# A change to a kernel

A Trainium2 kernel in Tile. Each change is traced through the code before it is run; then its result is given, and at the end why.

## The inputs

From the reference program:

~~~python
D_MODEL = 1024
BATCH = 1
SEQ = 1024
DEPTH = 1
EPS = 1e-6
SC_WIDTH = 1024
SC_CONV_WIDTH = 3
SSM_D_INNER = 1024
SSM_HEADDIM = 64
SSM_HEADS = SSM_D_INNER // SSM_HEADDIM
SSM_GROUPS = 4
SSM_HPG = SSM_HEADS // SSM_GROUPS
SSM_STATE = 128
SSM_CONV_WIDTH = 4
SSM_CHUNK = 128
SSM_CONV_DIM = SSM_D_INNER + 2 * SSM_GROUPS * SSM_STATE
GLA_HEADS = 4
GLA_KEY_DIM = D_MODEL // 2
GLA_VAL_DIM = D_MODEL
GLA_HEAD_K = GLA_KEY_DIM // GLA_HEADS
GLA_HEAD_V = GLA_VAL_DIM // GLA_HEADS
GLA_GATE_RANK = 16
GLA_GATE_NORMALIZER = 16.0
GLA_CHUNK = 64
N_BRANCHES = 3
D_FF = 4 * D_MODEL
SPLIT_SIZES = (
    SC_WIDTH, SC_WIDTH, SC_WIDTH,
    SSM_D_INNER, SSM_CONV_DIM, SSM_HEADS,
    GLA_KEY_DIM, GLA_KEY_DIM, GLA_VAL_DIM, GLA_VAL_DIM, GLA_GATE_RANK,
    N_BRANCHES * D_MODEL,
)
IN_WIDTH = 12320
kernel_name = "hybrid_conv_ssd_gla_block"
_drawn_inputs = setup_inputs
def setup_inputs(seed: int = 0) -> dict:
    key = jax.random.key(seed)
    ks = jax.random.split(key, 24)
    f32 = jnp.float32
    def nrm(k, shape, scale):
        return jax.random.normal(k, shape, f32) * scale
    dt0 = jnp.exp(jax.random.uniform(ks[7], (DEPTH, SSM_HEADS), f32, math.log(1e-3), math.log(1e-1)))
    return {
        "x": nrm(ks[0], (BATCH, SEQ, D_MODEL), 1.0),
        "norm_mix_w": 1.0 + nrm(ks[1], (DEPTH, D_MODEL), 0.02),
        "w_in": nrm(ks[2], (DEPTH, D_MODEL, IN_WIDTH), D_MODEL ** -0.5),
        "conv_a_w": nrm(ks[3], (DEPTH, SC_CONV_WIDTH, SC_WIDTH), SC_CONV_WIDTH ** -0.5),
        "w_out_a": nrm(ks[4], (DEPTH, SC_WIDTH, D_MODEL), SC_WIDTH ** -0.5),
        "ssm_conv_w": nrm(ks[5], (DEPTH, SSM_CONV_WIDTH, SSM_CONV_DIM), SSM_CONV_WIDTH ** -0.5),
        "ssm_conv_b": nrm(ks[6], (DEPTH, SSM_CONV_DIM), 0.02),
        "ssm_dt_bias": dt0 + jnp.log(-jnp.expm1(-dt0)),
        "ssm_a_log": jnp.log(jax.random.uniform(ks[8], (DEPTH, SSM_HEADS), f32, 1.0, 16.0)),
        "ssm_d": 1.0 + nrm(ks[9], (DEPTH, SSM_HEADS), 0.1),
        "ssm_norm_w": 1.0 + nrm(ks[10], (DEPTH, SSM_D_INNER), 0.02),
        "w_out_ssm": nrm(ks[11], (DEPTH, SSM_D_INNER, D_MODEL), SSM_D_INNER ** -0.5),
        "gla_w_gk2": nrm(ks[12], (DEPTH, GLA_GATE_RANK, GLA_KEY_DIM), GLA_GATE_RANK ** -0.5),
        "gla_b_gk": nrm(ks[13], (DEPTH, GLA_KEY_DIM), 0.1),
        "gla_norm_w": 1.0 + nrm(ks[14], (DEPTH, GLA_HEAD_V), 0.02),
        "w_out_gla": nrm(ks[15], (DEPTH, GLA_VAL_DIM, D_MODEL), GLA_VAL_DIM ** -0.5),
        "w_o": nrm(ks[16], (DEPTH, D_MODEL, D_MODEL), D_MODEL ** -0.5),
        "norm_mlp_w": 1.0 + nrm(ks[17], (DEPTH, D_MODEL), 0.02),
        "w_mlp_up": nrm(ks[18], (DEPTH, D_MODEL, D_FF), D_MODEL ** -0.5),
        "w_mlp_down": nrm(ks[19], (DEPTH, D_FF, D_MODEL), D_FF ** -0.5),
        "norm_f_w": 1.0 + nrm(ks[20], (D_MODEL,), 0.02),
    }
def setup_inputs(seed=0):
    import zlib
    import numpy as np
    out = dict(_drawn_inputs(seed))
    spreads = {}
    factors = {'ssm_conv_b': 4.13,
     'ssm_norm_w': 6.615,
     'gla_b_gk': 4.717,
     'gla_norm_w': 8.0,
     'norm_mlp_w': 3.618,
     'norm_f_w': 2.96}
    for name, (base, spread) in spreads.items():
        noise = np.random.default_rng([zlib.crc32(name.encode()), seed]).standard_normal(out[name].shape)
        drawn = base * np.exp(spread * noise) if base else spread * noise
        out[name] = __import__('jax').numpy.asarray(drawn.astype(out[name].dtype))
    for name, factor in factors.items():
        out[name] = (out[name] * factor).astype(out[name].dtype)
    return out
~~~

## The kernel

This version passes the check below. Parts that the changes do not touch are left out, as marked.

~~~python
from contextlib import ExitStack
import numpy as np
import concourse.bass as bass
import concourse.tile as tile
from concourse import mybir
from concourse._compat import with_exitstack
F32 = mybir.dt.float32
F32R = mybir.dt.float32r
U32 = mybir.dt.uint32
AF = mybir.ActivationFunctionType
ALU = mybir.AluOpType
PSUM = bass.MemoryType.PSUM
DRAM = bass.MemoryType.DRAM
P = 128
D = 1024
T = 1024
KT = D // P
H = 512
EPS = 1e-6
N_FF = 32
XS, BM, CM, QQ, KK, GATE0 = 0, 8, 12, 16, 20, 24
N_PLAIN = 6
PAIR_A, PAIR_AB, PAIR_GATE, PAIR_Z, PAIR_G = 0, 8, 12, 21, 25
C_NMIX, C_CA, C_CS, C_CB, C_D, C_SN, C_GB, C_GN, C_NM, C_NF, C_DTB, C_ALOG = (
    0, 8, 32, 96, 112, 120, 128, 132, 134, 142, 150, 151)
N_COLS = 152
@with_exitstack
def hybrid_block_kernel(ctx: ExitStack, tc: tile.TileContext, xT, w_in, w_v, w_pair, w_gk2, w_small, w_out, w_o,
                        w_up, w_dn, cols, ident, causal, place, outT):
    nc = tc.nc
    V, S, G, PE = nc.vector, nc.scalar, nc.gpsimd, nc.tensor
    const = ctx.enter_context(tc.tile_pool(name="const", bufs=1))
    dram = ctx.enter_context(tc.tile_pool(name="dram", bufs=1, space=DRAM))
    wp = ctx.enter_context(tc.tile_pool(name="wp", bufs=1))
    psums = ExitStack()
    psg = psums.enter_context(tc.tile_pool(name="psg", bufs=4, space=PSUM))
    pss = psums.enter_context(tc.tile_pool(name="pss", bufs=4, space=PSUM))
    uid = [0]
    def nm(s):
        uid[0] += 1
        return f"{s}_{uid[0]}"
    def small_psum():
        return pss.tile([P, H], F32, tag="s", name=nm("ps"))
    col = const.tile([P, N_COLS], F32, name="col")
    nc.sync.dma_start(col, cols)
    def c1(i):
        return col[:, i : i + 1]
    def load_w(src):
        raw = wp.tile([P, H], F32, tag="wf", name=nm("wf"), bufs=7)
        nc.sync.dma_start(raw, src)
        return raw
    def new_w():
        return wp.tile([P, H], F32, tag="wf", name=nm("wt"), bufs=7)
    def split_w(raw, pool=None):
        hi = wp.tile([P, H], F32R, tag="wh", name=nm("wh"), bufs=4)
        S.copy(hi, raw)
        lo = (pool or wp).tile([P, H], F32R, tag="wl", name=nm("wl"), bufs=1 if pool else 3)
        V.tensor_sub(lo, raw, hi.bitcast(F32))
        return hi, lo
    banks = [psg]
    def bank():
        return banks[0].tile([P, H], F32, tag="g", name=nm("pg"))
    def hs(h):
        return slice(h * H, (h + 1) * H)
    def kc(t, k):
        return t[:, k * P : (k + 1) * P]
    def gemm(src, a_hi, a_lo, order=range(KT), halves=None, new=None):
        w = halves or [split_w(load_w(src[i])) for i in range(2)]
        ps = [(new or bank)() for _ in range(2)]
        for n, k in enumerate(order):
            hi, lo = (kc(t, k % 4) for t in w[k // 4])
            for x, a, first, last in ((hi, a_hi, True, False), (hi, a_lo, False, False), (lo, a_hi, False, True)):
                for h in range(2):
                    PE.matmul(ps[h], lhsT=x, rhs=a[k][:, hs(h)], start=(n == 0 and first),
                              stop=(n == len(order) - 1 and last))
        return ps
    def strassen(src, ops, cc):
        def product(ps, w, op, start):
            hi, lo = split_w(w)
            for k in range(4):
                a_hi, a_lo = op[k]
                for n, (x, a) in enumerate(((hi, a_hi), (hi, a_lo), (lo, a_hi))):
                    PE.matmul(ps, lhsT=kc(x, k), rhs=a, start=(start and k == 0 and n == 0), stop=(k == 3 and n == 2),
                              skip_group_check=True)
        a11, a12, s4, a22, s1, n2, s3 = ops
        b11, b12, b21, b22 = (load_w(src[i]) for i in range(4))
        t1, t2 = new_w(), new_w()
        p1, p3 = bank(), bank()
        m1, w7, u4 = (cc.tile([P, H], F32, tag=n, name=nm(n), bufs=2) for n in ("m1", "w7", "u4"))
        product(p1, b11, a11, True)
        V.tensor_sub(t1, b12, b11)
        S.copy(m1, p1)
        V.tensor_sub(b12, b22, b12)
        product(p3, b12, s3, True)
        yield
        V.tensor_sub(t2, t1, b22)
        p2, p4 = bank(), bank()
        product(p2, t2, n2, True)
        V.tensor_tensor(m1, p2, m1, ALU.add)
        V.tensor_tensor(w7, p3, m1, ALU.add)
        product(p4, t1, s1, True)
        product(p1, b21, a12, False)
        V.tensor_add(b21, b21, t2)
        V.tensor_tensor(u4, p4, w7, ALU.add)
        yield
        product(p3, b21, a22, True)
        product(p4, b22, s4, False)
        V.tensor_tensor(w7, p3, w7, ALU.add)
        V.tensor_tensor(m1, p4, m1, ALU.add)
        yield p1, m1, w7, u4
    def split(src, hi, lo, scale=None):
        if scale is None:
            S.copy(hi, src)
            V.tensor_sub(lo, src, hi.bitcast(F32))
        else:
            S.activation(hi, src, AF.Copy, scale=scale)
            V.scalar_tensor_tensor(lo, src, scale, hi.bitcast(F32), ALU.mult, ALU.subtract)
    def a_sums(fa, fb, s1, n2, s3, s4, new, sa=None, sb=None):
        t = new()
        V.tensor_sub(t, fa[:, hs(0)], fa[:, hs(1)])
# ... lines 121 to 137 left out
    rbc = const.tile([P, T], F32, name="rbc")
    onesd = const.tile([P, P], F32, name="onesd")
    G.memset(onesd, 1.0 / D)
    ones256 = const.tile([P, P], F32, name="ones256")
    G.memset(ones256, 1.0 / 256.0)
    epsc = const.tile([P, 1], F32, name="epsc")
    G.memset(epsc, EPS)
    ms_d = dram.tile([4, T], F32, name="ms_d")
    rs_d = dram.tile([4, T], F32, name="rs_d")
    yr_d = {b: dram.tile([KT, P, T], F32, name=f"yr_d{b}") for b in (0, 2)}
    y_d = [dram.tile([KT, P, T], F32, name=f"y_d{b}") for b in range(3)]
    g_d = dram.tile([3 * KT, 2, P, H], F32, name="g_d")
    acum_d = dram.tile([16, T], F32, name="acum_d")
    ea_d = dram.tile([16, T], F32, name="ea_d")
    ap = ctx.enter_context(tc.tile_pool(name="ap", bufs=1))
    def parts(pool, tag):
        return ([pool.tile([P, T], F32R, tag=f"{tag}h{k}", name=nm(f"{tag}h")) for k in range(KT)],
                [pool.tile([P, T], F32R, tag=f"{tag}l{k}", name=nm(f"{tag}l")) for k in range(KT)])
    xh, xl = parts(ap, "a")
    def mean_rows(ps, ones, t):
        for h in range(2):
            PE.matmul(ps[32 * h : 32 * h + 32], lhsT=ones[:, 0:32], rhs=t[:, hs(h)], start=True, stop=True)
    stage = ExitStack()
    pp = stage.enter_context(tc.tile_pool(name="pp", bufs=1, side="right"))
    def wide(name):
        return pp.tile([P, T], F32, tag="w", name=nm(name), bufs=2)
    mw = ExitStack()
    mc = mw.enter_context(tc.tile_pool(name="mc", bufs=1))
    sp = mw.enter_context(tc.tile_pool(name="sp", bufs=1))
    p0s = ExitStack()
    p0 = p0s.enter_context(tc.tile_pool(name="p0", bufs=1, side="right"))
    x0 = [p0.tile([P, T], F32, name=f"x0_{k}") for k in range(KT)]
    wsm = sp.tile([P, KT, 32], F32, tag="st", name="wsm", bufs=2)
    ps = small_psum()
    ready = const.tile([P, 1], F32, name="ready")
    S.activation(ready, epsc, AF.Exp)
    for _ in range(8):
# ... lines 175 to 183 left out
    for k in range(KT):
        sq = sp.tile([P, T], F32, tag="ce" if k % 4 else "mt", name=nm("sq"), bufs=3)
# ... lines 186 to 193 left out
    for h, ps in enumerate((ps, small_psum())):
        for n, sq in enumerate(sums):
            PE.matmul(ps, lhsT=onesd, rhs=sq[:, hs(h)], start=(n == 0), stop=(n == 1))
        S.activation(rbc[:, hs(h)], ps, AF.Sqrt, bias=epsc)
        V.reciprocal(rbc[:, hs(h)], rbc[:, hs(h)])
    def plain_proj(src, out, new=None, **kw):
        ps = gemm(src, xh, xl, new=new, **kw)
        for h in range(2):
            V.tensor_tensor(out[:, hs(h)], ps[h], rbc[:, hs(h)], ALU.mult)
    def in_proj(j, out, func=AF.Copy, scale=1.0):
        ps = gemm(w_in[j], xh, xl)
        for h in range(2):
            S.activation(out[:, hs(h)], ps[h], func, scale=scale)
        return ps
    idn = mc.tile([P, P], F32, name="idn")
    nc.sync.dma_start(idn, ident)
    cmask = mc.tile([P, P], U32, name="cmask")
    nc.sync.dma_start(cmask, causal.bitcast(U32))
    wgk = mc.tile([P, H], F32R, name="wgk")
# ... lines 213 to 215 left out
    gkx = mc.tile([P, T], F32R, name="gkx")
    G.memset(gkx.bitcast(F32), 0.0)
    gmask = mc.tile([P, H], F32, name="gmask")
    G.memset(gmask, 1.0)
    G.memset(gmask.rearrange("p (n l) -> p n l", l=P)[:, :, 0:1], 0.0)
    def sums(out, src):
        for h in range(2):
            V.tensor_tensor_scan(out[:, hs(h)], gmask, src[:, hs(h)], 0.0, ALU.mult, ALU.add)
    dtT = mc.tile([P, KT, 16], F32, name="dtT")
    weT = mc.tile([P, KT, 16], F32, name="weT")
    acT = mc.tile([P, KT, 16], F32, name="acT")
    decs = mc.tile([P, KT, 16], F32, name="decs")
    def late(tag, n=T):
        return lp.tile([P, n], F32, tag=tag, name=nm(tag))
    def ch(t, c):
        return t[:, c * P : (c + 1) * P]
    def dt_part(raw):
        for r in (32, 64, 96):
            S.copy(gkx[r : r + 16], raw[r : r + 16])
        gkl = sp.tile([P, T], F32R, tag="ce", name="gkl", bufs=3)
        V.tensor_sub(gkl[64:80], raw[64:80], gkx[64:80].bitcast(F32))
        S.copy(gkx[64:80], gkl[64:80].bitcast(F32))
        raw = raw[0:16]
        V.tensor_scalar(raw, raw, col[0:16, C_DTB : C_DTB + 1], None, ALU.add)
        al = col[0:16, C_ALOG : C_ALOG + 1].broadcast_to([16, P])
        ps = small_psum()
# ... lines 242 to 244 left out
        tmp = sp.tile([P, KT, KT, 16], F32, tag="mt", name="dt_tmp", bufs=3)
# ... lines 246 to 251 left out
        S.activation(e, e, AF.Exp, scale=-1.0)
        V.tensor_scalar(u, e, 1.0, None, ALU.add)
        S.activation(lu, u, AF.Ln)
        S.activation(iu, lu, AF.Exp, scale=-1.0)
# ... lines 256 to 262 left out
    def dt_sums(ad):
        ps = small_psum()
# ... lines 265 to 268 left out
        S.activation(decs, tot, AF.Exp, scale=256.0)
# ... lines 270 to 272 left out
        rows = [sp.tile([P, T], F32, tag="mt", name=nm("rows"), bufs=3)[0:16] for _ in range(2)]
# ... lines 274 to 282 left out
    def conv_rest(j, pre, out):
        cw = C_CS + 4 * j
        for i in range(1, 4):
            V.scalar_tensor_tensor(out[:, i:T], pre[:, 0 : T - i], c1(cw + 3 - i), out[:, i:T], ALU.mult, ALU.add)
        S.activation(pre, out, AF.Tanh)
        V.scalar_tensor_tensor(out, pre, 1.0, out, ALU.add, ALU.mult)
    def conv4(j, out):
        pre = wide("pre")
        src = in_proj(j, pre)
        cw = C_CS + 4 * j
        for h in range(2):
            S.activation(out[:, hs(h)], src[h], AF.Identity, scale=c1(cw + 3), bias=c1(C_CB + j))
        conv_rest(j, pre, out)
    def conv4_plain(j, pre, out):
        cw = C_CS + 4 * j
        S.activation(out, pre, AF.Identity, scale=c1(cw + 3), bias=c1(C_CB + j))
        conv_rest(j, pre, out)
    def bc_tiles():
        return [sp.tile([P, T], F32, tag=f"a{2 + i}", name=nm("bT")) for i in range(2)]
    def ssd_group(g, bT, cT, xs):
        cb = sp.tile([P, KT, P], F32, tag="b0", name=nm("cb"))
        btok = sp.tile([P, KT, P], F32, tag="b1", name=nm("btok"))
        xdt = lp.tile([P, KT, 256], F32, tag="c0", name=nm("xdt"))
        xwe = lp.tile([P, KT, 256], F32, tag="c1", name=nm("xwe"))
# ... lines 307 to 330 left out
        for q in range(4):
# ... lines 332 to 338 left out
            for i in range(2):
# ... lines 340 to 345 left out
                else:
                    tmp = sp.tile([P, 256], F32, tag="tmp", name=nm("tmp"), bufs=2)
# ... lines 348 to 350 left out
        for t in range(2):
            mts = []
            eb = sp.tile([P, T], F32, tag="ce", name=nm("eb"), bufs=3)
            for r in range(2):
                hd = 4 * g + 2 * t + r
                nc.sync.dma_start(eb[64 * r : 64 * r + 64], ea_d[hd : hd + 1, :].broadcast_to([64, T]))
                bc = sp.tile([P, T], F32, tag="bc", name=nm("bc"), bufs=2)
                nc.sync.dma_start(bc, acum_d[hd : hd + 1, :].broadcast_to([P, T]))
                mt = sp.tile([P, KT, P], F32, tag="mt", name=nm("mt"), bufs=3)
# ... lines 360 to 382 left out
    def gla_head(hd):
        def t4r(tag, bufs, name):
            return (lp if tag in "qk" else sp).tile([P, T], F32R, tag=tag, name=nm(name), bufs=bufs)
# ... lines 386 to 389 left out
        e, m, gc = (sp.tile([P, T], F32, tag="mt", name=nm(n), bufs=3) for n in ("e", "m", "gc"))
# ... lines 391 to 395 left out
        S.activation(e, e, AF.Exp, scale=-1.0)
        S.activation(e, e, AF.Ln, bias=1.0)
        V.tensor_sub(m, m, e)
        sums(gc, m)
        def blk(t):
            return t.rearrange("p (b l) -> p b l", l=P)
        g3 = blk(gc)
        dec = sp.tile([P, KT], F32, tag="dec", name=nm("dec"))
        S.activation(dec, g3[:, :, P - 1], AF.Exp, scale=1.0 / 16.0)
        V.tensor_tensor(blk(m), g3, g3[:, :, 63:64].broadcast_to([P, KT, P]), ALU.subtract)
        S.activation(e, m, AF.Exp, scale=1.0 / 16.0)
        S.activation(m, m, AF.Exp, scale=-1.0 / 16.0)
        qi, ke = (sp.tile([P, T], F32, tag="ce", name=nm(n), bufs=3) for n in ("qi", "ke"))
        S.activation(qi, gc, AF.Exp, scale=1.0 / 16.0)
        V.tensor_tensor(blk(ke), g3[:, :, P - 1 : P].broadcast_to([P, KT, P]), g3, ALU.subtract)
        S.activation(ke, ke, AF.Exp, scale=1.0 / 16.0)
# ... lines 412 to 415 left out
        vh = lp.tile([P, KT, 256], F32R, tag="c0", name=nm("vh"))
        vl = lp.tile([P, KT, 256], F32R, tag="c1", name=nm("vl"))
# ... lines 418 to 430 left out
        sb = sp.tile([P, KT, P], F32, tag="b0", name=nm("sb"))
# ... lines 432 to 438 left out
        sh, sl = t4r("mt", 3, "sh"), t4r("mt", 3, "sl")
# ... lines 440 to 448 left out
        def prod3(out, a, b, start, stop):
            for n, (x, y) in enumerate(((a[0], b[0]), (a[0], b[1]), (a[1], b[0]))):
                PE.matmul(out, lhsT=x, rhs=y, start=(start and n == 0), stop=(stop and n == 2))
        o = [sp.tile([P, 4, 256], F32, tag="bc", name=nm("o"), bufs=2) for _ in range(2)]
        ss = sp.tile([P, KT], F32, tag="ss", name=nm("ss"))
        prev = ph = None
        for b2 in range(4):
            po = small_psum()
            pk = small_psum()
            for b in (2 * b2, 2 * b2 + 1):
# ... lines 459 to 465 left out
                if b < KT - 1:
                    st = sp.tile([P, 256], F32, tag="st", name=nm("st"), bufs=2)
# ... lines 468 to 472 left out
                    ph = [sp.tile([P, 256], F32R, tag="st" + t, name=nm("st" + t), bufs=2) for t in "hl"]
# ... lines 474 to 476 left out
            for b in (2 * b2, 2 * b2 + 1):
                junk = sp.tile([P, 256], F32, tag="tmp", name=nm("junk"), bufs=2)
                S.activation(junk, o[b // 4][:, b % 4, :], AF.Square, accum_out=ss[:, b : b + 1])
        S.activation(ss, ss, AF.Sqrt, bias=epsc, scale=1.0 / 256.0)
# ... lines 481 to 483 left out
        for t in range(2):
            ot = sp.tile([P, T], F32, tag="ce", name=nm("ot"), bufs=3)
# ... lines 486 to 491 left out
    def gate_plain(j):
        gt = wide("gt")
        in_proj(GATE0 + j, gt, AF.Tanh, scale=0.5)
        for h in range(2):
            nc.gpsimd.dma_start(g_d[j][h], gt[:, hs(h)])
    dt_raw = sp.tile([P, T], F32, tag="b0", name="dt_raw")
    pres = [wide("pre0"), wide("pre1")] + [sp.tile([P, T], F32, tag="bc", name=nm("pre"), bufs=2) for _ in range(2)]
# ... lines 499 to 509 left out
    placed = sp.tile([P, P], F32, tag="tmp", name="placed", bufs=2)
    nc.sync.dma_start(placed, place)
    strips = sp.tile([P, T], F32, tag="b1", name="strips")
    for h in range(2):
        ps = small_psum()
# ... lines 515 to 520 left out
        ps = small_psum()
        PE.matmul(ps, lhsT=placed, rhs=strips[:, hs(h)], start=True, stop=True)
# ... lines 523 to 532 left out
        split(x0[k], xh[k], xl[k], scale=c1(C_NMIX + k))
    p0s.close()
    lp = mw.enter_context(tc.tile_pool(name="lp", bufs=1, side="right", reuse_waits="tile"))
# ... lines 536 to 550 left out
    for j in range(N0, N_PLAIN):
        gate_plain(j)
    mw.close()
    psums.close()
    psb = ctx.enter_context(tc.tile_pool(name="psb", bufs=8, space=PSUM, reuse_waits="tile"))
    banks[0] = psb
    bp = ctx.enter_context(tc.tile_pool(name="bp", bufs=1, reuse_waits="tile"))
    def s_ops(pool, tag):
        ops = []
        for i in range(3):
            t = [[pool.tile([P, T], F32R, tag=f"{tag}{c}{3 * n + i}", name=nm("so")) for n in range(2)] for c in "hl"]
            ops.append([tuple(t[c][k // 2][:, hs(k % 2)] for c in range(2)) for k in range(4)])
        return ops
    order = (6, 7, 0, 1, 2, 3, 4, 5)
    with tc.tile_pool(name="xb", bufs=1, reuse_waits="tile") as xb:
# ... lines 566 to 570 left out
        ops = (a11, a12, s4, a22, s1, n2, s3)
        def row(name):
            return xb.tile([P, T], F32, tag="r", name=nm(name), bufs=6)
        def piece():
            return xb.tile([P, H], F32, tag="w7", name=nm("st"), bufs=2)
# ... lines 576 to 582 left out
        def gate_done(i, c):
            first = wide("g0")[:, hs(0)]
            for (h, n), src in zip(((1, 1), (0, 1), (1, 0), (0, 0)), (c[3], c[1], c[2], c[0])):
                dst = first if (h, n) == (0, 0) else src
                S.activation(dst, src, AF.Tanh, scale=0.5)
                nc.gpsimd.dma_start(g_d[N_PLAIN + 2 * i + n][h], dst)
        us = {}
        def a_done(j, c):
            c00, c01, c10, c11 = c
            p, u = row("p"), row("u")
            V.tensor_tensor(p[:, hs(0)], c00, c01, ALU.mult)
            V.tensor_tensor(p[:, hs(1)], c10, c11, ALU.mult)
            cw = C_CA + 3 * j
            S.activation(u, p, AF.Copy, scale=c1(cw + 2))
            for t in range(1, 3):
                V.scalar_tensor_tensor(u[:, t:T], p[:, 0 : T - t], c1(cw + 2 - t), u[:, t:T], ALU.mult, ALU.add)
            us[j] = u
        def ab_done(i, c):
            for h in range(2):
                for n in range(2):
                    u = us[2 * i + n]
                    V.tensor_tensor(u[:, hs(h)], c[2 * h + n], u[:, hs(h)], ALU.mult)
            for n in range(2):
                nc.gpsimd.dma_start(y_d[1][2 * i + n], us.pop(2 * i + n))
        def silu_times(b, i, c):
            rows = [row("yr") for _ in range(2)]
            for n in range(2):
                nc.sync.dma_start(rows[n], yr_d[b][2 * i + n])
            first = wide("z0")[:, hs(0)]
            for (h, n), src in zip(((1, 1), (0, 1), (1, 0), (0, 0)), (c[3], c[1], c[2], c[0])):
                dst = first if (h, n) == (0, 0) else src
                y = rows[n][:, hs(h)]
                V.scalar_tensor_tensor(y, src, 0.5, y, ALU.mult, ALU.mult)
                S.activation(dst, src, AF.Tanh, scale=0.5)
                V.scalar_tensor_tensor(y, dst, 1.0, y, ALU.add, ALU.mult)
            return rows
        def z_done(g, c):
# ... lines 620 to 624 left out
            def norm():
# ... lines 626 to 630 left out
                ms = xb.tile([P, KT], F32, tag="ms", name=nm("ms"), bufs=2)
# ... lines 632 to 640 left out
            later.append(norm)
        def g_done(hd, c):
            y = silu_times(2, hd, c)
            for n in range(2):
                nc.gpsimd.dma_start(y_d[2][2 * hd + n], y[n])
# ... lines 646 to 653 left out
        steps = [strassen(w_pair[at + i], ops, xb) for at, _, i in todo]
        next(steps[0])
        for n, (_, done, i) in enumerate(todo):
# ... lines 657 to 663 left out
        early = [row("ye") for _ in range(6)]
        for k, t in zip(order, early):
            nc.sync.dma_start(t, y_d[0][k])
        first_y = parts(bp, "b")
        for k, t in zip(order, early):
            split(t, first_y[0][k], first_y[1][k])
    mp = ctx.enter_context(tc.tile_pool(name="mp", bufs=1, reuse_waits="tile"))
    merged = [mp.tile([P, T], F32, tag=f"m{j}", name=nm("mg")) for j in range(KT)]
    with tc.tile_pool(name="yb", bufs=1, reuse_waits="tile") as yb:
        def piece():
            return yb.tile([P, H], F32, tag="gt", name=nm("gt"), bufs=3)
        for n, (b, pool, tag) in enumerate(((0, bp, "b"), (2, ap, "a"), (1, bp, "b"))):
            hi, lo = first_y if n == 0 else parts(pool, tag)
            for k in order[6:] if n == 0 else order:
                raw = wide("yr")
                nc.sync.dma_start(raw, y_d[b][k])
# ... lines 680 to 693 left out
        x2 = [mp.tile([P, T], F32, tag=f"m{j}", name=nm("x2")) for j in range(KT)]
# ... lines 695 to 700 left out
        ops = (a11, a12, s4, a22, s1, n2, s3)
        def residual(j, ps):
            xt = wide("xt")
            nc.sync.dma_start(xt, xT[j])
            for h in range(2):
                V.scalar_tensor_tensor(x2[j][:, hs(h)], ps[h], 0.5, xt[:, hs(h)], ALU.mult, ALU.add)
        def operands(j):
            split(x2[j], h2[j], l2[j], scale=c1(C_NM + j))
        def square(j, first):
            if first:
                S.activation(rbc, x2[j], AF.Square)
            else:
                sq = wide("sq")
                S.activation(sq, x2[j], AF.Square)
                G.tensor_tensor(rbc, rbc, sq, ALU.add)
# ... lines 716 to 719 left out
        last = (3, 7)
        ps = {j: [bank() for _ in range(2)] for j in last}
# ... lines 722 to 730 left out
        def x2_sums(k, s1_too, new):
            a_sums(x2[k], x2[k + 4], s1[k] if s1_too else None, n2[k], s3[k], s4[k], new, c1(C_NM + k), c1(C_NM + k + 4))
        for k in range(3):
            x2_sums(k, False, piece)
        for j in last:
            residual(j, ps[j])
        for j in last:
            operands(j)
        for j in last:
            square(j, False)
    stage.close()
    with tc.tile_pool(name="fb", bufs=1, reuse_waits="tile") as fb:
        n_pairs = N_FF // 2
        def fpiece(tag, n=H):
            return fb.tile([P, H], F32, tag=tag, name=nm(tag), bufs=1 if tag == "g0" else 2)[:, 0:n]
        def up_plain(i):
            c = [gemm(None, h2, l2, (0, 4, 1, 5, 2, 6, 3, 7), [split_w(load_w(w_up[i][n + m])) for m in (0, 2)])
                 for n in range(2)]
            return c[0][0], c[1][0], c[0][1], c[1][1]
        def up_done(c, last=False):
            pool, tag = (bp, "b") if last else (ap, "a")
            g_hi, g_lo = ([pool.tile([P, T], F32R, tag=f"{tag}{t}{6 + n}", name=nm("g" + t)) for n in range(2)]
                          for t in "hl")
            for (h, n), src in zip(((1, 1), (0, 1), (1, 0), (0, 0)), (c[3], c[1], c[2], c[0])):
                dst = src if src.tensor.name.startswith(("m1", "w7", "u4")) else fpiece("g0")
                S.activation(dst, src, AF.Relu)
                S.activation(dst, dst, AF.Square)
                split(dst, g_hi[n][:, hs(h)], g_lo[n][:, hs(h)])
            return g_hi, g_lo
        def down(i, g_hi, g_lo, pieces):
            for jj in range(4):
                hi, lo = split_w(load_w(w_dn[i][jj]))
                for c2 in range(2):
                    j = 2 * jj + c2
                    ps = [bank() for _ in pieces]
                    for k in range(2):
                        cs = slice(k * 256 + c2 * P, k * 256 + c2 * P + P)
                        for m, (w, g) in enumerate(((hi, g_hi), (hi, g_lo), (lo, g_hi))):
                            for p, t in zip(ps, pieces):
                                PE.matmul(p[:, 0 : t.stop - t.start], lhsT=w[:, cs], rhs=g[k][:, t],
                                          start=(k == 0 and m == 0), stop=(k == 1 and m == 2))
                    for p, t in zip(ps, pieces):
                        V.tensor_tensor(x2[j][:, t], p[:, 0 : t.stop - t.start], x2[j][:, t], ALU.add)
        def last_norm(t, tail):
            n = t.stop - t.start
            ssum = fpiece("u4", n)
            sqs = []
            for j in range(KT):
                sq = fpiece("m1", n) if j else ssum
                S.activation(sq, x2[j][:, t], AF.Square)
                sqs.append(sq)
                if 0 < j < KT - 2:
                    G.tensor_tensor(ssum, ssum, sq, ALU.add)
                yield
            ps = bank()[:, 0:n]
            for m, sq in enumerate((ssum, *sqs[-2:])):
                PE.matmul(ps, lhsT=onesd, rhs=sq, start=(m == 0), stop=(m == 2))
            sd = fpiece("w7", n)
            V.tensor_tensor(sd, ps, rbc[:, t], ALU.add)
            S.activation(sd, sd, AF.Sqrt)
            V.reciprocal(sd, sd)
            yield
            for j in range(KT):
                if j % 2 == 0:
                    res = bp.tile([P, 2, H], F32, tag=f"bh{j // 2}", name=nm("res"))[:, :, 0:n]
                if tail:
                    S.activation(x2[j][:, t], x2[j][:, t], AF.Copy, scale=c1(C_NF + j))
                    (G if j % 3 == 1 else V).tensor_tensor(res[:, j % 2], x2[j][:, t], sd, ALU.mult)
                else:
                    V.scalar_tensor_tensor(res[:, j % 2], x2[j][:, t], c1(C_NF + j), sd, ALU.mult, ALU.mult)
                if j % 2:
                    nc.sync.dma_start(outT[j - 1 : j + 1, :, t].rearrange("j p t -> p j t"), res)
                yield
        steps = {i: strassen(w_up[i], ops, fb) for i in range(1, n_pairs)}
        plain = up_plain(0)
        for k in range(4):
            if k == 3:
                news = ["m1", "w7", "u4"]
                x2_sums(k, True, lambda: fpiece(news.pop(0)))
            else:
                t, t1 = fpiece("m1"), fpiece("w7")
                S.activation(t, x2[k + 4][:, hs(1)], AF.Copy, scale=c1(C_NM + k + 4))
                V.scalar_tensor_tensor(t1, x2[k][:, hs(1)], c1(C_NM + k), t, ALU.mult, ALU.add)
                split(t1, *s1[k])
        g = up_done(plain)
        for h in range(2):
            ps = bank()
            PE.matmul(ps, lhsT=onesd, rhs=rbc[:, hs(h)], start=True, stop=True)
            V.tensor_scalar(rbc[:, hs(h)], ps, EPS, None, ALU.add)
        for j in range(KT):
            (G if j % 2 else V).tensor_tensor(x2[j], x2[j], rbc, ALU.mult)
        for i in range(1, n_pairs - 1):
            for _ in range(3):
                c = next(steps[i])
            down(i - 1, *g, (slice(0, H), slice(H, T)))
            if i == 1:
                V.scalar_tensor_tensor(rbc, rbc, EPS, rbc, ALU.mult, ALU.mult)
            g = up_done(c)
        i = n_pairs - 1
        for _ in range(3):
            c = next(steps[i])
        gs = (g, up_done(c, last=True))
        wt = [[ap.tile([P, T], F32R, tag=f"a{t}{q}", name=nm("wd")) for q in range(4)] for t in "hl"]
        for n in range(8):
            split(load_w(w_dn[i - 1 + n // 4][n % 4]), *(wt[m][n // 2][:, hs(n % 2)] for m in range(2)))
        pieces = (slice(0, H), slice(H, H + 256), slice(H + 256, T))
        before = iter(())
        for n, t in enumerate(pieces):
            norm = last_norm(t, n == len(pieces) - 1)
            for j in range(KT):
                ps = bank()[:, 0 : t.stop - t.start]
                for part, (g_hi, g_lo) in enumerate(gs):
                    w = 4 * part + j // 2
                    hi, lo = (wt[m][w // 2] for m in range(2))
                    for k in range(2):
                        at = (w % 2) * H + k * 256 + (j % 2) * P
                        for m, (x, a) in enumerate(((hi, g_hi), (hi, g_lo), (lo, g_hi))):
                            PE.matmul(ps, lhsT=x[:, at : at + P], rhs=a[k][:, t], start=(part == 0 and k == 0 and m == 0),
                                      stop=(part == 1 and k == 1 and m == 2))
                V.tensor_tensor(x2[j][:, t], ps, x2[j][:, t], ALU.add)
                next(norm)
                if j:
                    next(before, None)
                    if j > 3:
                        next(before, None)
            before = norm
        for _ in before:
            pass
def _tiles(w):
    n = w.shape[1] // P
    return np.ascontiguousarray(w.reshape(2, 4, P, n, P).transpose(3, 0, 2, 1, 4)).reshape(n, 2, P, H)
def _pairs(w):
    n = w.shape[1] // (2 * P)
    return np.ascontiguousarray(w.reshape(2, 4, P, n, 2, P).transpose(3, 0, 4, 2, 1, 5)).reshape(n, 4, P, H)
def _columns(v):
    return v.reshape(-1, P).T
# ... lines 867 to 913 left out
def kernel(**inputs):
    import concourse.bacc as bacc
    from concourse.bass_utils import run_bass_kernel_spmd
    arrays = _layout({n: np.asarray(a) for n, a in inputs.items()})
    nc = bacc.Bacc("TRN2", target_bir_lowering=False, num_devices=1)
    aps = [nc.dram_tensor(f"in_{n}_dram", a.shape, F32, kind="ExternalInput").ap() for n, a in arrays.items()]
    out = nc.dram_tensor("out_dram", (KT, P, T), F32, kind="ExternalOutput").ap()
    with tile.TileContext(nc) as tc:
        hybrid_block_kernel(tc, *aps, out)
    r = run_bass_kernel_spmd(nc, [{f"in_{n}_dram": a for n, a in arrays.items()}], core_ids=[0])
    return np.ascontiguousarray(np.asarray(r.results[0]["out_dram"]).reshape(D, T).T).reshape(1, T, D)
~~~

## The check

Each version is built for the chip and then run in the instruction-level simulator with its race detector on. The run must end, and the outputs must be finite and agree with the reference within bounds. A version can fail by a data race, a semaphore race, a deadlock, NaN or inf, wrong values, a read of memory that it has not written, or a refusal by the build. The simulator fills memory that was never written with NaN and refuses most reads of bytes that still belong to an earlier tile. Tile gives a tile its slot at its first write; tiles of one tag take their slots in the order in which the code first writes them, while other ready work may be reordered; a deadlock over slots is found when the kernel is built.

## Change 1, to the kernel above

~~~diff
--- before.py
+++ after.py
@@ -149,7 +149,10 @@
     g_d = dram.tile([3 * KT, 2, P, H], F32, name="g_d")
     acum_d = dram.tile([16, T], F32, name="acum_d")
     ea_d = dram.tile([16, T], F32, name="ea_d")
-    ap = ctx.enter_context(tc.tile_pool(name="ap", bufs=1))
+    hd = [dram.tile([7, P, 4 * H], F32, name=f"hd{g}") for g in range(4)]
+    x2_d = dram.tile([KT, P, T], F32, name="x2_d")
+    early_pools = ExitStack()
+    ap = early_pools.enter_context(tc.tile_pool(name="ap", bufs=1))
     def parts(pool, tag):
         return ([pool.tile([P, T], F32R, tag=f"{tag}h{k}", name=nm(f"{tag}h")) for k in range(KT)],
                 [pool.tile([P, T], F32R, tag=f"{tag}l{k}", name=nm(f"{tag}l")) for k in range(KT)])
@@ -554,7 +557,7 @@
     psums.close()
     psb = ctx.enter_context(tc.tile_pool(name="psb", bufs=8, space=PSUM, reuse_waits="tile"))
     banks[0] = psb
-    bp = ctx.enter_context(tc.tile_pool(name="bp", bufs=1, reuse_waits="tile"))
+    bp = early_pools.enter_context(tc.tile_pool(name="bp", bufs=1, reuse_waits="tile"))
     def s_ops(pool, tag):
         ops = []
         for i in range(3):
@@ -667,7 +670,7 @@
         first_y = parts(bp, "b")
         for k, t in zip(order, early):
             split(t, first_y[0][k], first_y[1][k])
-    mp = ctx.enter_context(tc.tile_pool(name="mp", bufs=1, reuse_waits="tile"))
+    mp = early_pools.enter_context(tc.tile_pool(name="mp", bufs=1, reuse_waits="tile"))
     merged = [mp.tile([P, T], F32, tag=f"m{j}", name=nm("mg")) for j in range(KT)]
     with tc.tile_pool(name="yb", bufs=1, reuse_waits="tile") as yb:
         def piece():
@@ -739,69 +742,33 @@
         for j in last:
             square(j, False)
     stage.close()
+    n_pairs = N_FF // 2
+    A11, A12, A22, S3, S1, N2, S4 = range(7)
     with tc.tile_pool(name="fb", bufs=1, reuse_waits="tile") as fb:
-        n_pairs = N_FF // 2
-        def fpiece(tag, n=H):
-            return fb.tile([P, H], F32, tag=tag, name=nm(tag), bufs=1 if tag == "g0" else 2)[:, 0:n]
+        def fpiece(tag):
+            return fb.tile([P, H], F32, tag=tag, name=nm(tag), bufs=1 if tag == "g0" else 2)
         def up_plain(i):
             c = [gemm(None, h2, l2, (0, 4, 1, 5, 2, 6, 3, 7), [split_w(load_w(w_up[i][n + m])) for m in (0, 2)])
                  for n in range(2)]
             return c[0][0], c[1][0], c[0][1], c[1][1]
-        def up_done(c, last=False):
-            pool, tag = (bp, "b") if last else (ap, "a")
-            g_hi, g_lo = ([pool.tile([P, T], F32R, tag=f"{tag}{t}{6 + n}", name=nm("g" + t)) for n in range(2)]
-                          for t in "hl")
-            for (h, n), src in zip(((1, 1), (0, 1), (1, 0), (0, 0)), (c[3], c[1], c[2], c[0])):
-                dst = src if src.tensor.name.startswith(("m1", "w7", "u4")) else fpiece("g0")
-                S.activation(dst, src, AF.Relu)
-                S.activation(dst, dst, AF.Square)
-                split(dst, g_hi[n][:, hs(h)], g_lo[n][:, hs(h)])
-            return g_hi, g_lo
-        def down(i, g_hi, g_lo, pieces):
-            for jj in range(4):
-                hi, lo = split_w(load_w(w_dn[i][jj]))
-                for c2 in range(2):
-                    j = 2 * jj + c2
-                    ps = [bank() for _ in pieces]
-                    for k in range(2):
-                        cs = slice(k * 256 + c2 * P, k * 256 + c2 * P + P)
-                        for m, (w, g) in enumerate(((hi, g_hi), (hi, g_lo), (lo, g_hi))):
-                            for p, t in zip(ps, pieces):
-                                PE.matmul(p[:, 0 : t.stop - t.start], lhsT=w[:, cs], rhs=g[k][:, t],
-                                          start=(k == 0 and m == 0), stop=(k == 1 and m == 2))
-                    for p, t in zip(ps, pieces):
-                        V.tensor_tensor(x2[j][:, t], p[:, 0 : t.stop - t.start], x2[j][:, t], ALU.add)
-        def last_norm(t, tail):
-            n = t.stop - t.start
-            ssum = fpiece("u4", n)
-            sqs = []
-            for j in range(KT):
-                sq = fpiece("m1", n) if j else ssum
-                S.activation(sq, x2[j][:, t], AF.Square)
-                sqs.append(sq)
-                if 0 < j < KT - 2:
-                    G.tensor_tensor(ssum, ssum, sq, ALU.add)
-                yield
-            ps = bank()[:, 0:n]
-            for m, sq in enumerate((ssum, *sqs[-2:])):
-                PE.matmul(ps, lhsT=onesd, rhs=sq, start=(m == 0), stop=(m == 2))
-            sd = fpiece("w7", n)
-            V.tensor_tensor(sd, ps, rbc[:, t], ALU.add)
-            S.activation(sd, sd, AF.Sqrt)
-            V.reciprocal(sd, sd)
-            yield
-            for j in range(KT):
-                if j % 2 == 0:
-                    res = bp.tile([P, 2, H], F32, tag=f"bh{j // 2}", name=nm("res"))[:, :, 0:n]
-                if tail:
-                    S.activation(x2[j][:, t], x2[j][:, t], AF.Copy, scale=c1(C_NF + j))
-                    (G if j % 3 == 1 else V).tensor_tensor(res[:, j % 2], x2[j][:, t], sd, ALU.mult)
-                else:
-                    V.scalar_tensor_tensor(res[:, j % 2], x2[j][:, t], c1(C_NF + j), sd, ALU.mult, ALU.mult)
-                if j % 2:
-                    nc.sync.dma_start(outT[j - 1 : j + 1, :, t].rearrange("j p t -> p j t"), res)
-                yield
-        steps = {i: strassen(w_up[i], ops, fb) for i in range(1, n_pairs)}
+        def up_done(i, c):
+            blk = [None] * 4
+            for n in (3, 1, 2, 0):
+                blk[n] = c[n] if i and n else fpiece(("g0", "m1", "w7", "u4")[n])
+                S.activation(blk[n], c[n], AF.Relu)
+                S.activation(blk[n], blk[n], AF.Square)
+            b11, b12, b21, b22 = blk
+            sa, sb = (ap.tile([P, T], F32, tag=f"a{t}{6 + i % 2}", name=nm("sh")) for t in "hl")
+            at = slice((i % 4) * H, (i % 4 + 1) * H)
+            V.tensor_sub(sa[:, hs(0)], b11, b21)
+            V.tensor_add(sa[:, hs(1)], b21, b22)
+            V.tensor_sub(sb[:, hs(0)], b11, sa[:, hs(1)])
+            V.tensor_add(sb[:, hs(1)], b12, sb[:, hs(0)])
+            to = hd[i // 4]
+            for n, t in ((A22, b22), (A12, b12), (A11, b11)):
+                nc.gpsimd.dma_start(to[n][:, at], t)
+            for n, t in ((S3, sa), (N2, sb)):
+                nc.gpsimd.dma_start(to[n : n + 2, :, at].rearrange("n p t -> p n t"), t.rearrange("p (n t) -> p n t", n=2))
         plain = up_plain(0)
         for k in range(4):
             if k == 3:
@@ -812,50 +779,171 @@
                 S.activation(t, x2[k + 4][:, hs(1)], AF.Copy, scale=c1(C_NM + k + 4))
                 V.scalar_tensor_tensor(t1, x2[k][:, hs(1)], c1(C_NM + k), t, ALU.mult, ALU.add)
                 split(t1, *s1[k])
-        g = up_done(plain)
+        steps = {i: strassen(w_up[i], ops, fb) for i in range(1, n_pairs)}
+        next(steps[1])
+        up_done(0, plain)
         for h in range(2):
             ps = bank()
             PE.matmul(ps, lhsT=onesd, rhs=rbc[:, hs(h)], start=True, stop=True)
             V.tensor_scalar(rbc[:, hs(h)], ps, EPS, None, ALU.add)
-        for j in range(KT):
-            (G if j % 2 else V).tensor_tensor(x2[j], x2[j], rbc, ALU.mult)
-        for i in range(1, n_pairs - 1):
-            for _ in range(3):
-                c = next(steps[i])
-            down(i - 1, *g, (slice(0, H), slice(H, T)))
-            if i == 1:
-                V.scalar_tensor_tensor(rbc, rbc, EPS, rbc, ALU.mult, ALU.mult)
-            g = up_done(c)
-        i = n_pairs - 1
-        for _ in range(3):
-            c = next(steps[i])
-        gs = (g, up_done(c, last=True))
-        wt = [[ap.tile([P, T], F32R, tag=f"a{t}{q}", name=nm("wd")) for q in range(4)] for t in "hl"]
-        for n in range(8):
-            split(load_w(w_dn[i - 1 + n // 4][n % 4]), *(wt[m][n // 2][:, hs(n % 2)] for m in range(2)))
-        pieces = (slice(0, H), slice(H, H + 256), slice(H + 256, T))
-        before = iter(())
-        for n, t in enumerate(pieces):
-            norm = last_norm(t, n == len(pieces) - 1)
-            for j in range(KT):
-                ps = bank()[:, 0 : t.stop - t.start]
-                for part, (g_hi, g_lo) in enumerate(gs):
-                    w = 4 * part + j // 2
-                    hi, lo = (wt[m][w // 2] for m in range(2))
-                    for k in range(2):
-                        at = (w % 2) * H + k * 256 + (j % 2) * P
-                        for m, (x, a) in enumerate(((hi, g_hi), (hi, g_lo), (lo, g_hi))):
-                            PE.matmul(ps, lhsT=x[:, at : at + P], rhs=a[k][:, t], start=(part == 0 and k == 0 and m == 0),
-                                      stop=(part == 1 and k == 1 and m == 2))
-                V.tensor_tensor(x2[j][:, t], ps, x2[j][:, t], ALU.add)
-                next(norm)
-                if j:
-                    next(before, None)
-                    if j > 3:
-                        next(before, None)
-            before = norm
-        for _ in before:
-            pass
+        for i in range(1, n_pairs):
+            next(steps[i])
+            if i + 1 < n_pairs:
+                next(steps[i + 1])
+            up_done(i, next(steps[i]))
+            if i <= KT:
+                j = i - 1
+                V.tensor_tensor(x2[j], x2[j], rbc, ALU.mult)
+                nc.gpsimd.dma_start(x2_d[j], x2[j])
+        V.scalar_tensor_tensor(rbc, rbc, EPS, rbc, ALU.mult, ALU.mult)
+    early_pools.close()
+    with (tc.tile_pool(name="da", bufs=1, reuse_waits="tile") as da,
+          tc.tile_pool(name="db", bufs=1, reuse_waits="tile") as db,
+          tc.tile_pool(name="dc", bufs=1, reuse_waits="tile") as dc,
+          tc.tile_pool(name="dd", bufs=1, reuse_waits="tile") as dd):
+        def quad(tag, dtype=F32, bufs=1, pool=da):
+            return pool.tile([P, 4, H], dtype, tag=tag, name=nm(tag), bufs=bufs)
+        cc = {n: quad(n) for n in ("c11", "c12", "c21", "c22", "u")}
+        for h, r in ((0, 1), (1, 2)):
+            for n in range(2):
+                nc.sync.dma_start(cc[f"c{r}{n + 1}"],
+                                  x2_d.rearrange("(j n) p t -> n p j t", n=2)[n][:, :, hs(h)])
+        def operand(g, r, m):
+            raw = quad("st", bufs=2, pool=db)
+            nc.sync.dma_start(raw, hd[g][r].rearrange("p (k t) -> p k t", k=4))
+            hi, lo = (quad(f"o{t}{m % 2}", F32R, pool=db) for t in "hl")
+            S.copy(hi, raw)
+            V.tensor_sub(lo, raw, hi.bitcast(F32))
+            return [(hi[:, k], lo[:, k]) for k in range(4)]
+        def product(ps, w, op, start):
+            hi = wp.tile([P, H], F32R, tag="wh", name=nm("wh"), bufs=4)
+            S.copy(hi.rearrange("p (k c) -> p k c", k=4), w)
+            lo = wp.tile([P, H], F32R, tag="wl", name=nm("wl"), bufs=3)
+            V.tensor_sub(lo.rearrange("p (k c) -> p k c", k=4), w, hi.bitcast(F32).rearrange("p (k c) -> p k c", k=4))
+            for k in range(4):
+                a_hi, a_lo = op[k]
+                for n, (x, a) in enumerate(((hi, a_hi), (hi, a_lo), (lo, a_hi))):
+                    PE.matmul(ps, lhsT=kc(x, k), rhs=a, start=(start and k == 0 and n == 0), stop=(k == 3 and n == 2),
+                              skip_group_check=True)
+            return hi, lo
+        def add(name, jj, ps):
+            V.tensor_tensor(cc[name][:, jj], ps, cc[name][:, jj], ALU.add)
+        def last_norm(ps, at):
+            sd = dc.tile([P, H], F32, tag="sd", name=nm("sd"), bufs=2)[:, 0 : at.stop - at.start]
+            V.tensor_tensor(sd, ps, rbc[:, at], ALU.add)
+            S.activation(sd, sd, AF.Sqrt)
+            V.reciprocal(sd, sd)
+            return sd.unsqueeze(1).broadcast_to([P, 4, at.stop - at.start])
+        n_groups = 4
+        for g in range(n_groups):
+            final = g == n_groups - 1
+            raw = []
+            for jj in range(4):
+                raw.append(quad("wr", bufs=6, pool=dd))
+                nc.sync.dma_start(raw[jj], w_dn[4 * g : 4 * g + 4, jj].rearrange("k p c -> p k c"))
+            b11, b12, b21, b22 = ([t[:, :, n * P : (n + 1) * P] for t in raw] for n in range(4))
+            op = operand(g, A11, 0)
+            pa = [bank() for _ in range(4)]
+            for jj in range(4):
+                product(pa[jj], b11[jj], op, True)
+                if g:
+                    add("u", jj, pa[jj])
+                else:
+                    S.copy(cc["u"][:, jj], pa[jj])
+            op = operand(g, A12, 1)
+            for jj in range(4):
+                product(pa[jj], b21[jj], op, False)
+                add("c11", jj, pa[jj])
+            op = operand(g, N2, 2)
+            pb = [bank() for _ in range(4)]
+            t2 = []
+            for jj in range(4):
+                V.tensor_sub(b11[jj], b12[jj], b11[jj])
+                t2.append(da.tile([P, 4, P], F32, tag="t2", name=nm("t2"), bufs=4))
+                V.tensor_sub(t2[jj], b11[jj], b22[jj])
+                product(pb[jj], t2[jj], op, True)
+                V.tensor_add(b21[jj], b21[jj], t2[jj])
+                add("u", jj, pb[jj])
+            op = operand(g, S1, 3)
+            pa = [bank() for _ in range(4)]
+            for jj in range(4):
+                product(pa[jj], b11[jj], op, True)
+                add("c22", jj, pa[jj])
+            if final:
+                for n in ("c12", "c21", "c22"):
+                    V.tensor_tensor(cc[n], cc[n], cc["u"], ALU.add)
+            op = operand(g, S4, 4)
+            for jj in range(4):
+                product(pa[jj], b22[jj], op, False)
+                V.tensor_sub(b12[jj], b22[jj], b12[jj])
+                add("c12", jj, pa[jj])
+            op = operand(g, S3, 5)
+            pb = [bank() for _ in range(4)]
+            for jj in range(4):
+                product(pb[jj], b12[jj], op, True)
+                add("c22", jj, pb[jj])
+            if not final:
+                op = operand(g, A22, 6)
+                for jj in range(4):
+                    product(pb[jj], b21[jj], op, False)
+                    add("c21", jj, pb[jj])
+        op = operand(n_groups - 1, A22, 6)
+        w = []
+        for jj in range(4):
+            hi = wp.tile([P, H], F32R, tag="wh", name=nm("wh"), bufs=4)
+            S.copy(hi.rearrange("p (k c) -> p k c", k=4), b21[jj])
+            lo = da.tile([P, H], F32R, tag=f"fl{jj}", name=nm("fl"))
+            V.tensor_sub(lo.rearrange("p (k c) -> p k c", k=4), b21[jj], hi.bitcast(F32).rearrange("p (k c) -> p k c", k=4))
+            w.append((hi, lo))
+        def by_weight(x, n, part=slice(0, H)):
+            for jj in range(4):
+                S.activation(x[:, jj, part], x[:, jj, part], AF.Copy, scale=c1(C_NF + 2 * jj + n))
+        def finish(x, n, part, at, sd):
+            V.tensor_tensor(x[:, :, part], x[:, :, part], sd, ALU.mult)
+            nc.sync.dma_start(outT.rearrange("(j n) p t -> n p j t", n=2)[n][:, :, at], x[:, :, part])
+        sq = [quad("sqa"), quad("sqb", pool=dc), quad("st", bufs=2, pool=db)]
+        for t, n in zip(sq, ("c11", "c12", "c22")):
+            S.activation(t, cc[n], AF.Square)
+        G.tensor_tensor(sq[0], sq[0], sq[1], ALU.add)
+        for t in (sq[0], sq[2]):
+            G.tensor_tensor(t[:, 0:2], t[:, 0:2], t[:, 2:4], ALU.add)
+        for n in range(2):
+            by_weight(cc[f"c1{n + 1}"], n)
+        by_weight(cc["c22"], 1)
+        def first_half():
+            ps = bank()
+            for n in range(2):
+                PE.matmul(ps, lhsT=onesd, rhs=sq[0][:, n], start=(n == 0), stop=(n == 1))
+            sd = last_norm(ps, hs(0))
+            for n in range(2):
+                finish(cc[f"c1{n + 1}"], n, slice(0, H), hs(0), sd)
+        c21 = cc["c21"]
+        for part in (slice(0, 256), slice(256, H)):
+            at = slice(H + part.start, H + part.stop)
+            mean = bank()[:, 0:256]
+            for n in range(2):
+                PE.matmul(mean, lhsT=onesd, rhs=sq[2][:, n, part], start=(n == 0), stop=False)
+            before = None
+            for jj in range(4):
+                for k in range(4):
+                    a_hi, a_lo = op[k]
+                    for n, (x, a) in enumerate(((w[jj][0], a_hi), (w[jj][0], a_lo), (w[jj][1], a_hi))):
+                        PE.matmul(pb[jj][:, part], lhsT=kc(x, k), rhs=a[:, part], start=False, stop=(k == 3 and n == 2),
+                                  skip_group_check=True)
+                x = c21[:, jj, part]
+                V.tensor_tensor(x, pb[jj][:, part], x, ALU.add)
+                sqj = dc.tile([P, 256], F32, tag="sqj", name=nm("sqj"), bufs=2)
+                S.activation(sqj, x, AF.Square)
+                S.activation(x, x, AF.Copy, scale=c1(C_NF + 2 * jj))
+                if before is not None:
+                    PE.matmul(mean, lhsT=onesd, rhs=before, start=False, stop=False)
+                before = sqj
+            PE.matmul(mean, lhsT=onesd, rhs=before, start=False, stop=True)
+            if part.start == 0:
+                first_half()
+            sd = last_norm(mean, at)
+            finish(c21, 0, part, at, sd)
+            finish(cc["c22"], 1, part, at, sd)
 def _tiles(w):
     n = w.shape[1] // P
     return np.ascontiguousarray(w.reshape(2, 4, P, n, P).transpose(3, 0, 2, 1, 4)).reshape(n, 2, P, H)
~~~

### Trace

1. Hunks, in order.
- Hunk 1: DRAM tiles `hd[0..3]`, each [7, 128, 2048], and `x2_d` [8, 128, 1024]; `ap` moves to `early_pools`.
- Hunks 2 and 3: `bp` and `mp` move to `early_pools`.
- Hunk 4: `up_done` now makes activation blocks and Strassen sums and stores them in `hd`. It touches `ap` tags ah6/ah7/al6/al7 and `fb` tags g0, m1, w7, u4. `down` and the old `last_norm` go.
- Hunk 5: the up steps are interleaved and `x2` is spilled. `early_pools.close()` follows, then pools `da`, `db`, `dc`, `dd` and a Strassen down projection over 4 groups. The tail is new, with banks of tag "g" and tag wh.

2. Pool nesting. On the left side the order is const, wp, ap, bp, mp; `fb` closes before `early_pools.close()`, which closes mp, bp, ap. `mc` and `sp` left at `mw.close()`, `pp` at `stage.close()`, and `psb` is PSUM. No SBUF pool of `ctx` lies above `ap`. The stack order holds.

3. Does the name `hd` collide? `ssd_group` assigns it as a local; `gla_head(hd)` and `g_done(hd, c)` take it as a parameter. In the printed lines no top-level loop rebinds it. Lines 536 to 550 are left out and are not guessed at.

4. Activation sums. `c` is (h0n0, h0n1, h1n0, h1n1), so `b11..b22` are a11, a12, a21, a22. `sa` holds a11-a21 = S3 and a21+a22 = S1. `sb` holds a11-S1 = N2 and a12+N2 = S4. The indices are S3=3, S1=4, N2=5, S4=6, so `to[n : n + 2]` writes 3:5 and 5:7. A11=0, A12=1 and A22=2 come from single DMAs. All seven planes are written. For i=0, 7, 15: column blocks 0, 3, 3 of hd[0], hd[1], hd[3]. Every block is filled before `operand` reads it, and both sides name the same DRAM tile.

5. `fb` slots (m1, w7, u4: 2; g0: 1). Order of m1 writes: k=3 piece, step 1, up_done(0), step 2. Step 1's `m1` lives until `up_done(1)`. The m1 of `up_done(0)` takes the piece's slot, and step 2's takes that of `up_done(0)` once its DMA has read it. Step 3's takes step 1's, after `up_done(1)`. The w7 and u4 of step 2 are first written at the next trip's first `next`, after `up_done(1)`. No wait turns back.

6. The "wf" tag has 7 slots. Is the interleave too much? After its second yield step i keeps b21 and b22. Step i+1's first section writes b11, b12, b21, b22 and t1: 5. The sum is 7. `t2` is created there, but first written after the yield, when step i's third section has freed two slots. It fits exactly, and slots are given at first write.

7. Banks in the up phase. The plain results hold 4 and `next(steps[1])` adds p1, p3: 6. In the loop step i holds p1, p2, p3, p4 and step i+1 adds p1, p3: 6 of 8 at most. The two mean banks come after `up_done(0)` and find room.

8. First section of step 1 before `up_done(0)`: it reads a11 and s3. The s1 split runs in the `for k in range(4)` loop, before `next(steps[1])`. The ah6..al7 tags were already taken by the old `up_done`; `s_ops` uses only numbers 0 to 5. The alternation `6 + i % 2` with one slot waits for the stores of i-2.

9. `x2` spill: i=1..8 gives j=0..7, each scaled by `rbc` and stored. `rbc` becomes EPS·rbc² only after the loop, so every j sees m+EPS, and the last norm adds EPS(m+EPS)². The scale cancels as before.

10. Accumulator load: "(j n) p t -> n p j t" puts j=2jj+n in `c{r}{n+1}`, row 1 for tokens 0:512, row 2 for 512:1024. `u` is first written by `S.copy` at g=0, every jj, before any add.

11. Weight blocks. The old `down` used column k*256+c2*128, so the quarters are (k0,c0), (k0,c1), (k1,c0), (k1,c1): b11, b12, b21, b22. `raw` is [P, 4 pairs, 512] and `op[k]` is pair 4g+k. The contraction matches.

12. Algebra. u += b11·A11 + T2n·N2; c11 += b11·A11 + b21·A12. c22 += T1·S1 and (b22-b12)·S3; c12 += T1·S1 + b22·S4; c21 += (b22-b12)·S3 + (b21+T2n)·A22. At g=3 u is complete after N2 and is added once to c12, c21, c22. This equals the passing `strassen` outputs p1, m1, w7, u4. The in-place updates follow need: b11 becomes T1 after its product with A11, b21 changes after A12, b12 after T1.

13. Slots in the groups. "wr" has 6: group g+1's third load waits for group g's raw[0], whose last reader is the A22 product. The operand loads of g stand earlier on the sync queue, so no cycle forms. oh/ol alternate; m=6 then m=0 share a tag and merely serialise. Banks: pa 4, pb 4, then new pa after the c11 adds and new pb after the u adds: 8.

14. SBUF bytes per partition:
- `da`: five quads 40960, t2 8192, fl 8192, sqa 8192 = 65536.
- `db`: st 16384, o tags 32768 = 49152.
- `dc`: 8192 + 4096 + 2048 = 14336.
- `dd`: 49152.
- `wp`: 14336 + 8192 + 6144 = 28672.
- const, printed: 608 + 4096 + 512 + 512 + 32 + 32 = 5792.

The total is 212640. The Trainium skill's SBUF page leaves about 208 KiB after the descriptor scratch. The printed tiles fit with about 200 bytes to spare. An unprinted const tile would matter; none is visible.

15. Tail PSUM. The four live `pb` banks hold the S3 product. Its first matmul had start=True over the bank and all 512 columns were then written, so the bits are set. The Trainium skill's PSUM page says a matmul without `first_mm` adds where the bit is set. The part matmuls with start=False therefore add onto S3 in 0:256 and later 256:512. `mean` has its own bank, so its start clears nothing of `pb`. Banks: 4 pb, mean, first_half, second mean: 7.

16. Tail slots. Four `wh` tiles stay live in four slots and nothing writes wh afterwards; the lo parts have their own `fl` tags. "sqj" has 2: jj+1 takes the slot of jj-1, whose matmul was issued before. "sd" has 2, and the third waits for the first half's finish. sq[2] takes an "st" slot after the operand copies.

17. Tail values. Squares of c11, c12, c22 precede `by_weight`. Folding [2:4] into [0:2] leaves two slices per sum, both multiplied by `onesd`. c21 is squared before its scale C_NF+2jj; c12 and c22 use 2jj+1. The second half sums c22 twice-folded plus four sqj: eight tiles. `finish` covers every j and token once.

18. Engine legality. GpSimd touches only SBUF in its `tensor_tensor` calls. Each Vector instruction has at most one PSUM input. GpSimd DMAs are F32 to F32. Matmul outputs stay within 512 fp32. The lhsT/rhs splits are F32R written by S and V. `unsqueeze(1)` with a step-0 broadcast on a Vector input is an ordinary pattern.

19. Reuse of early memory: with `reuse_waits="tile"` on the new pools, a first write on the bytes of `x2`, `sa` or `sb` still waits for the spill DMAs that read them. The reads of `x2_d` and `hd` are DRAM tiles tracked by Tile.

20. Weighing. No fault was followed to an end. The riskiest new access is the split accumulation into `pb[jj][:, part]`, started by `product(pb[jj], b12[jj], op, True)`. The remaining doubt is the SBUF margin of about 200 bytes with some lines unprinted. The forecast is a pass.

Verdict before the run: it passes the check (chance of passing: 82 in 100).

### Result

The version passed the check.

## Why change 1 passed

A near version deadlocked:

~~~text
DeadlockException: Deadlock detected!
Tile g0_2203_12419 (needed by I-12420, InstActivation from kernel.py::758) is waiting for a slot of tag 'g0' of pool 'fb' (bufs=1); all of that tag's slots are held by g0_2202_12416.
Tile m1_2256_12673 (needed by I-12693, InstTensorCopy from kernel.py::92) is waiting for a slot of tag 'm1' of pool 'fb' (bufs=2); all of that tag's slots are held by m1_2195_12378, m1_2226_12512.
[cut]
~~~

From that version to this one:

~~~diff
--- before.py
+++ after.py
@@ -755,5 +755,5 @@
             blk = [None] * 4
             for n in (3, 1, 2, 0):
-                blk[n] = c[n] if c[n].tensor.name.startswith(("m1", "w7", "u4")) else fpiece("g0")
+                blk[n] = c[n] if i and n else fpiece(("g0", "m1", "w7", "u4")[n])
                 S.activation(blk[n], c[n], AF.Relu)
                 S.activation(blk[n], blk[n], AF.Square)
~~~

The easiest place to break is `up_done(0, plain)`. There all four results are PSUM banks from `up_plain`, so each block needs its own SBUF tile. They cannot pass one after another through one slot: `V.tensor_sub(sa[:, hs(0)], b11, b21)` and the line after it each read two of them. The version takes `fpiece(("g0", "m1", "w7", "u4")[n])`, one tile from each of four tags. For i of 1 or more, blocks 1 to 3 are worked in place and only block 0 takes g0, so one g0 slot is enough.

The near version asked `startswith(("m1", "w7", "u4"))`. That is false for four banks, so it took four g0 tiles from a tag with bufs=1. The first, written for n=3, is still needed as `b22`. The second cannot be written, and the sums that would free the first stand behind it. The message shows this: `g0_2203_12419` waits and `g0_2202_12416` holds. The m1 wait at a tensor copy is likely the knock-on of `S.copy(m1, p1)` in a later Strassen step, since the held tiles are freed only by later `up_done` calls. The slot count comes from the code; that it deadlocks comes from the message.

On a chip. No chip run of this version is shown, and a pass in the simulator leaves that open.

The trace in hindsight. The pass was forecast for sound reasons, but the deciding place was only grazed. Step 5 lists "g0: 1" and follows m1, w7 and u4; it never counts the g0 tiles of `up_done(0)`, four blocks with one on g0.

Step 17 is false in "c22 twice-folded": one fold, `[2:4]` into `[0:2]`, leaves two slices, so each `mean` bank of the second half takes two plus four matmuls and covers eight j tiles; the first half's mean takes two matmuls.

Step 14 recounts to 212640 bytes, about 200 under the limit of about 208 KiB. Steps 3 and 14 leaned on left-out lines (a rebinding of `hd`, another const tile); the result settles both doubts for this build. Step 20 named the split accumulation as riskiest, while the near run broke at the g0 slots.

To carry over. When a helper picks scratch tiles by where its input lives, run it for the call whose inputs are all PSUM banks, and count per tag the tiles alive until their first common reader against that tag's bufs.
